# A change to a kernel

A Trainium2 kernel in raw Bass. Each change is traced through the code before it is run; then its result is given, and at the end why.

## The inputs

From the reference program:

~~~python
D_MODEL = 1024
BATCH = 1
SEQ = 256
DEPTH = 1
CHUNK = 64
N_META = 16
Q_BLOCK = 128
N_PAD = Q_BLOCK - N_META
PREFIX = N_PAD + N_META
MIX_WIDTH = D_MODEL
RET_HEADS = 4
RET_DV = (MIX_WIDTH // 2) // RET_HEADS
RET_DK = RET_DV // 2
FOX_HEADS = 8
FOX_DH = (MIX_WIDTH // 2) // FOX_HEADS
D_FF = 2816
CONV_W = 3
ROPE_BASE = 10000.0
EPS = 1e-6
NEG = -1e30
RET_QK = RET_HEADS * RET_DK
RET_V = RET_HEADS * RET_DV
FOX_W = FOX_HEADS * FOX_DH
SPLIT_POINTS = (RET_QK, 2 * RET_QK, 2 * RET_QK + RET_V, 2 * RET_QK + 2 * RET_V,
                2 * RET_QK + 2 * RET_V + FOX_W, 2 * RET_QK + 2 * RET_V + 2 * FOX_W,
                2 * RET_QK + 2 * RET_V + 3 * FOX_W)
IN_WIDTH = 2 * RET_QK + 2 * RET_V + 3 * FOX_W + FOX_HEADS
DEPTH_2 = 2
SB_HEADS = 8
SB_HEAD_DIM = 64
SB_WIDTH = SB_HEADS * SB_HEAD_DIM
CONV_CH = D_MODEL // 2
CONV_K = 31
NORM_EPS = 1e-6
LN_EPS = 1e-5
IN_SIZES = [SB_WIDTH, SB_WIDTH, SB_WIDTH, CONV_CH, CONV_CH, D_MODEL, D_MODEL]
def setup_inputs(seed=0):
    out = dict(first_inputs(seed))
    for name, value in second_inputs(seed + 1).items():
        if name != "x":
            out[name + "_2"] = value
    return out
def setup_inputs(seed=0):
    import zlib
    import numpy as np
    out = dict(_drawn_inputs(seed))
    spreads = {}
    factors = {'ret_norm_g': 5.411,
     'ffn_norm_g': 3.419,
     'conv_b': 5.02,
     'conv_b_2': 3.576,
     'conv_ln_b_2': 6.626}
    for name, (base, spread) in spreads.items():
        noise = np.random.default_rng([zlib.crc32(name.encode()), seed]).standard_normal(out[name].shape)
        drawn = base * np.exp(spread * noise) if base else spread * noise
        out[name] = __import__('jax').numpy.asarray(drawn.astype(out[name].dtype))
    for name, factor in factors.items():
        out[name] = (out[name] * factor).astype(out[name].dtype)
    return out
~~~

## The kernel

This version passes the check below. Parts that the changes do not touch are left out, as marked.

~~~python
from contextlib import ExitStack
import numpy as np
import concourse.bass as bass
from concourse import mybir
F32 = mybir.dt.float32
F32R = mybir.dt.float32r
ALU = mybir.AluOpType
ACT = mybir.ActivationFunctionType
P = 128
D = 1024
DC = D // P
SEQ, META = 256, 16
T = META + SEQ
# ... lines 14 to 16 left out
RET_H, RET_DK, RET_DV, CHUNK = 4, 64, 128, 64
FOX_H, FOX_DH = 8, 64
# ... lines 19 to 23 left out
G_LAST, G_FIRST_LAST = 2 + 3 * LAYERS, 3 + 3 * LAYERS
PAD = 112
EPS, LN_EPS, NEG, HIDDEN = 1e-6, 1e-5, -1e30, -2.0 ** 103
S8 = DC * P
# ... lines 28 to 48 left out
PRM_G = 0
# ... lines 50 to 55 left out
PRM_LNB = PRM_LNG + LAYERS * CC
PRM_N = PRM_LNB + LAYERS * CC
o = 0
SC1 = {}
for name, n in [("later", T), ("mask", FOX_MASK), ("dist", RETW), ("cos", T), ("sin", T), ("prob", 2 * FOX_W),
                ("probT", 2 * FOX_W), ("decay", 2 * RETW), ("qz", CC * P), ("wff", DC * FOX_H), ("wffg", DC * FOX_H),
                ("fbias", 1), ("lf", 3 * P), ("mx", 6), ("nmx", 4), ("rsum", 4), ("rinv", 4)]:
    SC1[name] = (o, n)
    o += n
# ... lines 65 to 70 stand in the diff
for name, n in [("kpad", CC * 384), ("u", CC * (CONV_K - 1 + T)), ("y", CC * T), ("keep", 2 * SBW),
                ("attn", 2 * SBW)]:
    SC2[name] = (o, n)
    o += n
# ... lines 75 to 100 left out
FOX_AT = [6, 8, 10, 12, 14]
# ... lines 102 to 104 left out
FV, FQ, FK, RQ, RK, RV, RG = 0, 4, 5, 12, 14, 16, 20
ROTQ, ROTK, RET_O, RET_DECAY, RET_SQ = 0, 2, 12, 4, 8
SPARE_SUM, SPARE_MASK = 8, 9
VV, QQ, GSB, GCV = 0, 4, 8, 16
def build(nc, hT, meta2, w8, w11, wff, fbias, prm_d, cst1_d, cst_d, outT):
    ctx = ExitStack()
    with ctx:
        def sb(name, shape, dt=F32):
            return ctx.enter_context(nc.sbuf_tensor(name, shape, dt))
        def sem(name):
            return ctx.enter_context(nc.semaphore(name))
        raw = sb("raw", [P, 4, S11])
        whi = sb("whi", [P, 4, S11], F32R)
        wlo = sb("wlo", [P, 4, S11], F32R)
        h = sb("h", [P, DC, T])
        xh = sb("xh", [P, DC, T], F32R)
        xl = sb("xl", [P, DC, T], F32R)
        ax = sb("ax", [P, FC, 2, T], F32R)
        ah, al = ax[:, :, 0, :], ax[:, :, 1, :]
        proj = sb("proj", [P, 24, T])
# ... lines 125 to 131 left out
        acc = sb("acc", [P, T])
        sq = sb("sq", [P, 2, T])
        rinv = sb("rinv", [P, T])
# ... lines 135 to 139 left out
        def s1(name):
            a, n = SC1[name]
            return scr[:, a:a + n]
# ... lines 143 to 145 left out
        later, fmask, dist, cos, sin = (s1(x) for x in ("later", "mask", "dist", "cos", "sin"))
        fmaskr = ax[:, SPARE_MASK:SPARE_MASK + 2, :, :].rearrange("p c s t -> p (c s t)")[:, 0:FOX_MASK]
        csumr = ax[0:P, SPARE_SUM, 0, :]
        prob, probT, decay_a = (s1(x).rearrange("p (b n) -> p b n", b=2) for x in ("prob", "probT", "decay"))
        prob_tail = s1("prob")[:, 0:T]
        qz = s1("qz").rearrange("p (c n) -> p c n", c=CC)
        decay_b = proj[:, RET_DECAY:RET_DECAY + 4, :].rearrange("p c t -> p (c t)")[:, 0:2 * RETW].rearrange("p (b n) -> p b n", b=2)
# ... lines 153 to 159 stand in the diff
        u = s2("u").rearrange("p (c n) -> p c n", c=CC)
        y = s2("y").rearrange("p (c n) -> p c n", c=CC)
        keep, attn = (s2(x).rearrange("p (b n) -> p b n", b=2) for x in ("keep", "attn"))
        gate = s2("gate").rearrange("p (b n) -> p b n", b=2)
# ... lines 164 to 167 left out
        W = [ctx.enter_context(nc.psum_tensor(f"W{i}", [P, 512], F32)) for i in range(4)]
        XP = ctx.enter_context(nc.psum_tensor("XP", [P, 2, 512], F32))
        XQ = ctx.enter_context(nc.psum_tensor("XQ", [P, 2, 512], F32))
        X = [XP[:, 0, :], XP[:, 1, :], XQ[:, 0, :], XQ[:, 1, :]]
        fox_out = XQ[:, :, FOX_W:]
        tail_out = XQ[:, 1, FOX_W:].rearrange("p (c h q) -> p c h q", c=CC, h=2)
        raw_landed = [sem(f"raw_landed{j}") for j in range(4)]
        hi_ready = [sem(f"hi_ready{j}") for j in range(4)]
        lo_ready = [sem(f"lo_ready{j}") for j in range(4)]
        mm_done = sem("mm_done")
        evac_done = sem("evac_done")
        xh_ready, xl_ready = sem("xh_ready"), sem("xl_ready")
        sq_ready, acc_done = sem("sq_ready"), sem("acc_done")
        acc_zero = sem("acc_zero")
        stat_mm, var_ready, sqrt_ready, r_ready = (sem(x) for x in ("stat_mm", "var_ready", "sqrt_ready", "r_ready"))
        conv_ready, act_ready = sem("conv_ready"), sem("act_ready")
        prod_ready, half_added = sem("prod_ready"), sem("half_added")
# ... lines 185 to 202 stand in the diff
        gain_step, gain_ready = sem("gain_step"), sem("gain_ready")
        fin_zero, fin_sq, fin_add, fin_mm, fin_var, fin_sqrt, fin_ready, fin_h = (
            sem(x) for x in ("fin_zero", "fin_sq", "fin_add", "fin_mm", "fin_var", "fin_sqrt", "fin_ready", "fin_h"))
        meta_sq, meta_sum, meta_h, meta_hi, meta_lo = (
            sem(x) for x in ("meta_sq", "meta_sum", "meta_h", "meta_hi", "meta_lo"))
        wo_half = sem("wo_half")
        glu_sig, u_ready, conv_step = (sem(x) for x in ("glu_sig", "u_ready", "conv_step"))
        v2_mm, v2_ready = sem("v2_mm"), sem("v2_ready")
        z_mm, soft_step, keep_ready, cum_mm, attn_ready, o_mm, o_hi, o_lo, hide_ready, tap_first = (
            sem(x) for x in ("z_mm", "soft_step", "keep_ready", "cum_mm", "attn_ready", "o_mm", "o_hi", "o_lo",
                             "hide_ready", "tap_first"))
        ln_step, ln_sum, ln_mm, ln_cent, ln_sq, ln_var, ln_sqrt, ln_rcp, ln_norm, ln_silu, s_hi, s_lo = (
            sem(x) for x in ("ln_step", "ln_sum", "ln_mm", "ln_cent", "ln_sq", "ln_var", "ln_sqrt", "ln_rcp", "ln_norm",
                             "ln_silu", "s_hi", "s_lo"))
        sig_ready, mix_ready, mix_hi, mix_lo = (
            sem(x) for x in ("sig_ready", "mix_ready", "mix_hi", "mix_lo"))
        out_ready, out_sent = sem("out_ready"), sem("out_sent")
# ... lines 220 to 229 left out
        def _(sp):
            def load(g, src, j, cols, first=False):
                if not first:
                    sp.wait_ge(hi_ready[j], g)
                    sp.wait_ge(lo_ready[j], g)
                sp.dma_start(raw[:, j, 0:cols], src).then_inc(raw_landed[j], 16)
            def slab8(n):
                return w8[bass.ds(n, 1), :, :].rearrange("a p c -> p (a c)")
            def slab11(n):
                return w11[bass.ds(n, 1), :, :].rearrange("a p c -> p (a c)")
            def loads(n, g, slab, first_slab, cols):
# ... lines 241 to 252 stand in the diff
            load(0, slab8(3), 3, S8, first=True)
            sp.dma_start(scr[:, 0:SC1_CONST], cst1_d).then_inc(c1_landed, 16)
            sp.dma_start(m2[:, :, :], meta2).then_inc(m2_landed, 16)
            sp.dma_start(prm[:, PRM_CW1:], prm_d[:, PRM_CW1:]).then_inc(taps_landed, 16)
            loads(N_QKV1 - 1, 1, slab8, W8_QKV1 + 4, S8)
            loads(N_WO, G_WO1, slab8, W8_WO1, S8)
            loads(N_UP, G_UP1, slab8, W8_UP1, S8)
            loads(N_DN, G_DN1, slab11, 0, S11)
            with sp.Fori(0, LAYERS) as l:
                g, n8, n11 = G_LAYER + PER_LAYER * l, W8_LAYER + W8_PER * l, W11_LAYER + W11_PER * l
                loads(N_UP, g + L_UPA, slab8, n8 + W8_UPA, S8)
# ... lines 264 to 271 left out
            for m in range(0, DC, 2):
                sp.wait_ge(out_ready, m + 2)
                sp.dma_start(outT[:, m:m + 2, :], h[:, m:m + 2, META:T]).then_inc(out_sent, 16)
            sp.wait_ge(out_sent, 16 * DC // 2)
        @block.gpsimd
        def _(pool):
            def lo(g, j, cols):
                pool.wait_ge(hi_ready[j], g + 1)
                pool.tensor_tensor(wlo[:, j, 0:cols], raw[:, j, 0:cols], whi[:, j, 0:cols].bitcast(F32),
                                   ALU.subtract).then_inc(lo_ready[j], 1)
            def los(n, g, kind):
                cols, slots = kind
                with pool.Fori(0, n) as i:
                    for j in slots:
                        lo(g + i, j, cols)
# ... lines 287 to 294 stand in the diff
            pool.tensor_copy(selr[:, :], ident[0:P, 0:FOX_H]).then_inc(sel_step, 1)
            pool.wait_ge(sel_step, 1)
            pool.tensor_copy(selr[FOX_LO, :], ident[FOX_LO, FOX_LO]).then_inc(sel_step, 1)
            pool.wait_ge(sel_step, 2)
            pool.tensor_copy(tailr[:, :].rearrange("p (h q) -> p h q", h=FOX_H),
                             selr[:, :].bitcast(F32).rearrange("p (h q) -> p h q", q=1).to_broadcast(
                                 [P, FOX_H, T - 2 * P])).then_inc(mask_ready, 1)
            pool.memset(qz[:, :, :], 0.0).then_inc(qz_zero, 1)
            pool.wait_ge(c1_landed, 16)
# ... lines 304 to 316 left out
        def _(act):
            def hi(g, j, cols, first=False):
                act.wait_ge(raw_landed[j], 16 * g + 16)
                if not first:
                    act.wait_ge(mm_done, 4 * g + j - 3)
                act.activation(whi[:, j, 0:cols], raw[:, j, 0:cols], ACT.Copy).then_inc(hi_ready[j], 1)
            def hi_ahead(g, j, own, nxt):
                dg, slot, cols, _ = ahead(j, own, nxt)
# ... lines 325 to 331 left out
            def square(p, m, b, t=0):
                act.activation(sq[:, b, t:], h[:, bass.ds(m, 1), t:], ACT.Square).then_inc(sq_ready, 1)
            def ffn_up(g, f, p, own, nxt, conv=False, t=0, fin=False):
                ta = T_A if conv else t
                def group(i, own, nxt, first=False):
                    for j in range(4):
# ... lines 338 to 342 left out
                        if j % 2 == 0 and conv:
                            act.wait_ge(evac_done, 4 * (g + i) + j + 1)
                            act.activation(actv[:, b, t:], gate[:, b, t:T], ACT.Identity,
                                           scale=prm[:, bass.ds(PRM_CW1 + CONV_W * c, 1)],
                                           bias=prm[:, bass.ds(PRM_CB1 + c, 1)]).then_inc(cv_first, 1)
# ... lines 348 to 416 left out
            def first_out_proj(g, p, t):
# ... lines 418 to 428 left out
                tail(5)
                hi_ahead(g + 1, 2, K8D, K8D)
                hi_ahead(g + 1, 3, K8D, K8D)
# ... lines 432 to 448 stand in the diff
                act.activation(vT[0:r, b, :], X[bank][0:r, :], ACT.Copy).then_inc(vt_ready, 1)
            def tail_query(c):
                act.wait_ge(evac_done, FQ + 2 * c + 1)
                act.wait_ge(qz_zero, 1)
                for half in range(2):
                    p0, q0, w = 64 * half, 2 * (T - 2 * P) * c + (T - 2 * P) * half, T - 2 * P
                    act.activation(qz[p0:p0 + 64, c, q0:q0 + w], proj[p0:p0 + 64, FQ + 2 * c, 2 * P:T],
                                   ACT.Copy).then_inc(qz_ready, 1)
# ... lines 457 to 466 left out
            def fox_probT(i):
                act.wait_ge(ft_mm, i + 1)
                if i == TAIL:
                    act.activation(probT[:, 0, :], X[2][:, 0:FOX_W], ACT.Copy).then_inc(ft_ready, 1)
                else:
                    act.activation(probT, XQ[:, :, 0:FOX_W], ACT.Copy).then_inc(ft_ready, 1)
            def fox_hi(i):
                act.wait_ge(fo_mm, i + 1)
                if i == TAIL:
                    for half in range(2):
                        p0 = 64 * half
                        act.activation(ah[p0:p0 + 64, CC:DC, 2 * P:T], tail_out[p0:p0 + 64, :, half, :],
                                       ACT.Copy).then_inc(fo_hi, 1)
                else:
                    act.activation(ah[:, CC + i, 0:2 * P].rearrange("p (b n) -> p b n", b=2), fox_out,
                                   ACT.Copy).then_inc(fo_hi, 1)
            def ret_decay(hd):
                if hd == 0:
                    act.wait_ge(c1_landed, 16)
# ... lines 486 to 489 left out
            def ret_vT(hd):
# ... lines 491 to 493 left out
                act.activation(vT2[:, hd, :], X[2][:, 0:3 * P], ACT.Copy).then_inc(rt_ready, 1)
            def ret_square(hd):
                act.wait_ge(ro_mm, hd + 1)
                act.activation(proj[:, RET_O + hd, :], X[3][:, 0:T], ACT.Copy).then_inc(ro_copy, 1)
# ... lines 498 to 504 stand in the diff
                if s == TURN_V + 1:
                    for b, bank in enumerate((0, 1, 3)):
                        values_on_tokens(b, bank)
                if RET_T < s <= RET_T + RET_H:
                    ret_vT(s - RET_T - 1)
                hi_ahead(s // 4, s % 4, K8A, K8A)
                if s == 2:
# ... lines 512 to 521 stand in the diff
                    tail_query(FOX_AT.index(s))
                if s - 4 in FOX_AT:
                    fox_hi(FOX_AT.index(s - 4))
                if s in (RET_S - 1, RET_S):
# ... lines 526 to 529 left out
                if RET_V < s <= RET_V + RET_H:
# ... lines 531 to 535 left out
            act.wait_ge(evac_done, 4 * N_QKV1)
            act.activation(proj[:, RG:RG + 4, :], proj[:, RG:RG + 4, :], ACT.Silu).then_inc(rg_ready, 1)
            hi_ahead(G_WO1, 1, K8D, K8D)
            for hd in range(RET_H):
                act.wait_ge(ro_ready, hd + 1)
                act.activation(ah[:, hd, :], proj[:, RET_O + hd, :], ACT.Copy).then_inc(ro_hi, 1)
# ... lines 542 to 546 left out
            def mixer(g, l, p, t):
                def first_tap(c):
                    act.wait_ge(u_ready, CC * l + c + 1)
                    act.activation(y[:, c, :], u[:, c, 0:T], ACT.Identity,
                                   scale=prm[:, PRM_CW2 + CC * CONV_K * l + CONV_K * c:PRM_CW2 + CC * CONV_K * l + CONV_K * c + 1],
                                   bias=prm[:, PRM_CB2 + CC * l + c:PRM_CB2 + CC * l + c + 1]).then_inc(tap_first, 1)
# ... lines 553 to 609 left out
                for c in range(CC):
                    act.wait_ge(ln_norm, CC * l + c + 1)
                    act.activation(y[:, c, :], y[:, c, :], ACT.Silu, scale=prm[:, PRM_LNG + CC * l + c:PRM_LNG + CC * l + c + 1],
                                   bias=prm[:, PRM_LNB + CC * l + c:PRM_LNB + CC * l + c + 1]).then_inc(ln_silu, 1)
# ... lines 614 to 640 left out
        def _(dve):
            def lo_ahead(g, j, own, nxt):
                dg, slot, cols, pools = ahead(j, own, nxt)
                if slot not in pools:
                    dve.wait_ge(hi_ready[slot], g + dg + 1)
                    dve.tensor_tensor(wlo[:, slot, 0:cols], raw[:, slot, 0:cols], whi[:, slot, 0:cols].bitcast(F32),
                                      ALU.subtract).then_inc(lo_ready[slot], 1)
            def norm_factor(p, t=0, fin=False):
                dve.wait_ge(stat_mm, p + 1)
                dve.tensor_scalar(rinv[:, t:], X[3][:, t:T], 1.0 / D, EPS * EPS if fin else EPS, ALU.mult,
                                  ALU.add).then_inc(var_ready, 1)
                if fin:
                    dve.wait_ge(fin_mm, 1)
                    dve.tensor_scalar(fin_r[:, T_B:], X[2][:, T_B:T], 1.0 / D, EPS, ALU.mult, ALU.add).then_inc(fin_var, 1)
                dve.wait_ge(sqrt_ready, p + 1)
                dve.reciprocal(rinv[:, t:], rinv[:, t:]).then_inc(r_ready, 1)
            def scaled(out, bank, n, t=0):
                dve.wait_ge(mm_done, n)
                return dve.tensor_tensor(out, W[bank][:, t:T], rinv[:, t:], ALU.mult)
            def take_lo(p, m, t=0):
                dve.wait_ge(xh_ready, split_base(p) + m + 1)
                dve.scalar_tensor_tensor(xl[:, bass.ds(m, 1), t:], h[:, bass.ds(m, 1), t:],
                                         prm[:, bass.ds(PRM_G + 8 * p + m, 1)],
                                         xh[:, bass.ds(m, 1), t:].bitcast(F32), ALU.mult, ALU.subtract).then_inc(xl_ready, 1)
            def add_square(p, m, b, t=0, first=False):
                dve.wait_ge(sq_ready, 8 * p + m + 1)
# ... lines 667 to 673 stand in the diff
                                         ALU.mult, ALU.add).then_inc(evac_done, slabs)
            def residual_halves(m, bank, n, coef, r):
                dve.wait_ge(mm_done, n)
                dve.scalar_tensor_tensor(h[:, bass.ds(m, 1), T_B:], W[bank][:, 0:T - T_B], coef, h[:, bass.ds(m, 1), T_B:],
                                         ALU.mult, ALU.add).then_inc(half_added, 1)
                dve.wait_ge(half_added, DC * r + m + 1)
                dve.scalar_tensor_tensor(h[:, bass.ds(m, 1), T_B:], W[bank][:, T - T_B:], coef, h[:, bass.ds(m, 1), T_B:],
                                         ALU.mult, ALU.add).then_inc(evac_done, 2)
            def residual_tail(p, m, b, n, t):
                dve.wait_ge(evac_done, n)
# ... lines 684 to 686 left out
            def clear_sum():
                dve.memset(acc[:, :], 0.0).then_inc(acc_zero, 1)
            def ffn_up(g, f, p, own, nxt, conv=False, t=0, fin=False):
                ta, tb = T_A if conv else t, t
                early = 2 if own[1] else 1
                def group(i, own, nxt, first=False):
                    for j in range(4):
# ... lines 694 to 697 left out
                        if j % 2 == 0:
                            scaled(gate[:, b, 2 + ta:T + 2], j, n, ta).then_inc(evac_done, 1)
# ... lines 700 to 757 left out
            def gains():
                last, first = (prm[:, PRM_G + DC * k:PRM_G + DC * k + DC] for k in (G_FIRST_LAST, 2))
# ... lines 760 to 808 left out
            def first_out_proj(g, p, t):
                def add(m):
# ... lines 811 to 830 left out
                add(5)
# ... lines 832 to 834 left out
                add(6)
                lo_ahead(g + 1, 2, K8D, K8D)
                tail(6)
                add(7)
                lo_ahead(g + 1, 3, K8D, K8D)
                tail(7)
# ... lines 841 to 860 stand in the diff
                return BLK[b][1] - BLK[b][0]
            def forget_gates():
# ... lines 863 to 874 stand in the diff
                for b in range(3):
                    both = X[2][0:rows(b), FOX_H * b:FOX_H * b + FOX_H].rearrange("p (r n) -> p r n", r=1)
                    dve.tensor_scalar(lf_s[0:rows(b), b, 0:5:4, :], both.to_broadcast([rows(b), 2, FOX_H]),
                                      -1.0 / FOX_DH ** -0.5, None, ALU.mult).then_inc(lf_ready, 1)
            def forget_parts():
                dve.wait_ge(c_mm, 1)
                dve.tensor_copy(csumr, X[2][0:P, 0:T]).then_inc(c_ready, 1)
                dve.wait_ge(c_ready, 1)
                dve.tensor_tensor(csumr[FOX_LO, :], X[2][FOX_LO, 0:T], csumr[FOX_LO, :].bitcast(F32),
                                  ALU.subtract).then_inc(c_ready, 1)
# ... lines 885 to 897 left out
            def fox_probs(i):
                dve.wait_ge(fl_exp, 4 * i + (1 if i == TAIL else 4))
                dve.reciprocal(rsinv, rsum).then_inc(fp_step, 1)
# ... lines 901 to 904 left out
                for b, cols in enumerate((FOX_A, FOX_B)):
                    w = P * (b + 1)
                    dve.tensor_tensor(prob[:, :, cols], prob[:, :, cols], rsinv[:, :, b:b + 1].to_broadcast([P, 2, w]),
                                      ALU.mult).then_inc(fp_ready, 1)
            def fox_lo(i):
                if i == TAIL:
                    for half in range(2):
                        p0 = 64 * half
                        dve.wait_ge(fo_hi, FOX_PAIRS + half + 1)
                        dve.tensor_tensor(al[p0:p0 + 64, CC:DC, 2 * P:T], tail_out[p0:p0 + 64, :, half, :],
                                          ah[p0:p0 + 64, CC:DC, 2 * P:T].bitcast(F32), ALU.subtract).then_inc(fo_lo, 1)
                    return
                dve.wait_ge(fo_hi, i + 1)
# ... lines 918 to 935 stand in the diff
                d, n = decays[i], RET_AT[2]
                for half in range(2):
                    dve.scalar_tensor_tensor(d[0:T - 2 * P, half, n:RETW], ret_last(half), RET_DK ** -0.5,
                                             d[0:T - 2 * P, half, n:RETW], ALU.mult, ALU.mult).then_inc(rs_ready, 1)
                dve.scalar_tensor_tensor(d[:, :, 0:n], XP[:, :, 0:n], RET_DK ** -0.5, d[:, :, 0:n], ALU.mult,
# ... lines 941 to 954 stand in the diff
                    dve.wait_ge(r_ready, 1)
                if s == TURN_V:
                    forget_tokens()
                if s == TURN_V + 1:
                    forget_parts()
                if s - 2 in FOX_AT:
                    fox_probs(FOX_AT.index(s - 2))
                if s - 1 in FOX_AT:
                    fox_max(FOX_AT.index(s - 1))
                if RET_S < s <= RET_S + 2:
# ... lines 965 to 971 stand in the diff
                    forget_logs()
                if s > RET_SUM:
# ... lines 974 to 994 stand in the diff
            ffn_down(G_DN1, 2, K8S, 1.0, T_B, two_norms=True)
            dve.wait_ge(zero_set, 2)
            def mixer(g, l, p, t):
                def taps(s):
                    for c, k, own, before in TAPS[s]:
# ... lines 1000 to 1004 left out
                        dve.scalar_tensor_tensor(y[:, c, :], u[:, c, k:k + T], w, y[:, c, :], ALU.mult,
                                                 ALU.add).then_inc(conv_step, 1)
                def keeps(c):
                    dve.wait_ge(soft_step, 3 * (CC * l + c) + 3)
                    dve.scalar_tensor_tensor(keep, XP[:, :, 0:SBW], 0.0, keep, ALU.max, ALU.add).then_inc(keep_ready, 1)
                def out_lo(c):
                    dve.wait_ge(o_hi, CC * l + c + 1)
                    dve.tensor_tensor(al[:, c, :], X[2][:, 0:T], ah[:, c, :].bitcast(F32), ALU.subtract).then_inc(o_lo, 1)
                ga = g + N_MIX
                for s in range(4 * N_MIX):
# ... lines 1015 to 1020 left out
                    if s == LN_FROM:
                        dve.wait_ge(conv_step, TAP_N * (l + 1))
                        dve.tensor_tensor(acc[:, :], y[:, 0, :], y[:, 1, :], ALU.add).then_inc(ln_step, 1)
# ... lines 1024 to 1122 left out
        def _(pe):
# ... lines 1124 to 1126 left out
            def slab(g, j, rhs, out, at=0, start=True, stop=True, each=None):
                pe.wait_ge(lo_ready[j], g + 1)
                for k, (mh, ml) in enumerate(rhs):
# ... lines 1130 to 1134 left out
                    ins = pe.matmul(out, wlo[:, j, w], mh, start=False, stop=stop and k == len(rhs) - 1,
                                    skip_group_check=True)
# ... lines 1137 to 1141 left out
            X_RHS = x_rhs()
# ... lines 1143 to 1145 left out
            def project(g, j, rhs, each=None, behind=3, t=0):
                emptied(4 * g + j - behind)
                slab(g, j, rhs, W[j][:, t:T], each=each).then_inc(mm_done, 1)
# ... lines 1149 to 1192 left out
            def ffn_down(g, f, t=0):
                def group(i, first=False):
                    for j in range(4):
# ... lines 1196 to 1198 left out
                        if t == T_B:
                            halves(g + i, j, f, half, j - half, first and j < 2).then_inc(mm_done, 1)
                            continue
                        slab(g + i, j, a_rhs(t)[half * HALF:(half + 1) * HALF], W[j - half][:, t:T], start=half == 0,
                             stop=half == 1, each=(al_ready, FC * f + half * HALF, 0) if first and j < 2 else None).then_inc(mm_done, 1)
                group(0, first=True)
                with pe.Fori(1, N_DN) as i:
                    group(i)
            def out_proj(g, rhs, ready, behind=(3, 3, 3, 3), t=0):
                first_pair(g, (rhs, rhs), ready, behind, t=(t, t))
                for n in range(2, 4 * N_WO):
                    project(g + n // 4, n % 4, rhs, behind=behind[n] if n < 4 else 3, t=t)
            def mm(out, lhsT, rhs, start):
                return pe.matmul(out, lhsT, rhs, start=start, stop=True, skip_group_check=True)
            def turn(out, c, src, b):
                a, e = BLK[b]
# ... lines 1215 to 1226 stand in the diff
                    ins = mm(X[2][0:e - a, FOX_H * b:FOX_H * b + FOX_H], ff_s[:, a:e], ident[0:FOX_H, 0:FOX_H], b == 0)
                ins.then_inc(lt_mm, 1)
            def forget_sums():
                pe.wait_ge(lf_ready, 3)
                pe.wait_ge(c1_landed, 16)
                for b, (a, e) in enumerate(BLK):
                    ins = mm(X[2][0:P, a:T], lf_s[0:e - a, b, :, :].rearrange("p r n -> p (r n)"),
                             later[0:e - a, 0:T - a], b == 0)
                ins.then_inc(c_mm, 1)
            def fox_logits(c):
                if c == 0:
                    pe.wait_ge(vt_ready, 3)
                    pe.wait_ge(c_ready, 2)
# ... lines 1240 to 1243 left out
                pe.wait_ge(evac_done, FK + 2 * c + 1)
# ... lines 1245 to 1289 left out
            def tail_values():
                pe.wait_ge(ft_ready, FOX_PAIRS + 1)
                w = 2 * (T - 2 * P)
                for c in range(CC):
                    for b in range(3):
                        r = BLK[b][1] - BLK[b][0]
                        ins = mm(X[3][:, FOX_W + w * c:FOX_W + w * c + w], vT[0:r, b, P * c:P * c + P],
                                 probT[0:r, 0, P * b + w * c:P * b + w * c + w], b == 0)
                ins.then_inc(fo_mm, 1)
            def ret_turn(hd):
                pe.wait_ge(evac_done, RV + hd + 1)
                if hd == 0:
                    pe.wait_ge(ft_ready, FOX_PAIRS + 1)
                else:
                    pe.wait_ge(rt_ready, hd)
                    pe.wait_ge(rs_ready, 3 if hd == 1 else 6)
                for b, (a, e) in enumerate(BLK):
# ... lines 1307 to 1313 stand in the diff
                    pe.wait_ge(rs_ready, 3)
                    pe.wait_ge(rt_ready, 1)
                for b in range(3):
                    a, e = BLK[b]
                    w = T - RET_FROM[b]
                    for part in range(2):
                        for half in range(2):
                            p0 = 32 * (2 * i + half)
                            out = X[half][0:e - a, RET_AT[b]:RET_AT[b] + w] if b < 2 else ret_last(half)
                            ins = mm(out, proj[p0:p0 + 32, ROTK + part, a:e], proj[p0:p0 + 32, ROTQ + part, RET_FROM[b]:T],
                                     b != 1 and part == 0)
                ins.then_inc(rs_mm, 1)
            def ret_values(hd):
# ... lines 1327 to 1333 left out
                for b in range(3):
                    r = BLK[b][1] - BLK[b][0]
                    ins = mm(X[3][:, RET_FROM[b]:T], vT2[0:r, hd, P * b:P * b + P],
                             decays[hd // 2][0:r, hd % 2, RET_AT[b]:RET_AT[b] + T - RET_FROM[b]], b == 0)
                ins.then_inc(ro_mm, 1)
            def ret_sums(hd):
                pe.wait_ge(ro_sq, hd + 1)
# ... lines 1341 to 1347 stand in the diff
                    mm(X[0][:, 0:T], vT[:, 0, 0:P], vT[:, 0, 0:T], True)
# ... lines 1349 to 1359 stand in the diff
                    forget_sums()
                    pe.wait_ge(evac_done, FV + CC)
                    for b, bank in enumerate((0, 1, 3)):
                        for c in range(CC):
                            ins = turn(X[bank], c, proj[:, FV + c, :], b)
                        ins.then_inc(vt_mm, 1)
                if s in FOX_AT[:FOX_PAIRS]:
                    fox_logits(FOX_AT.index(s))
                if s == FOX_AT[TAIL]:
# ... lines 1369 to 1391 left out
            for c in range(4):
                ins = slab(G_WO1, 2 + c // 2, ret, W[c][:, T_A:T], at=CC * (c % 2), start=False,
                           each=(ro_lo, 0, 0) if c == 0 else None)
# ... lines 1395 to 1500 left out
def branch_slabs(w):
    cols = chunk_cols(0, DC)
# ... lines 1503 to 1505 left out
def constants():
# ... lines 1507 to 1523 left out
    half = RET_DK // 2
# ... lines 1525 to 1527 left out
    first = np.concatenate([later, mask, dist, np.cos(ang), np.sin(ang)], 1)
    return first.astype(np.float32), every.astype(np.float32)
def kernel(**inputs):
# ... lines 1531 to 1538 left out
    cols = chunk_cols(0, DC)
# ... lines 1540 to 1544 left out
    for l in range(LAYERS):
        for f in ("ffn1", "ffn2"):
            up = [tiles(w, c) for c in chunk_cols(0, FC) for w in (a[f + "_w_gate_2"][l], a[f + "_w_up_2"][l])]
            if f == "ffn2":
                w = a["w_in_2"][l]
                cols = (interleaved(chunk_cols(1536, 4), chunk_cols(2048, 4)) + chunk_cols(1024, 4)
# ... lines 1551 to 1566 left out
    first, every = constants()
# ... lines 1568 to 1587 left out
~~~

## The check

Each version is built for the chip and then run in the instruction-level simulator with its race detector on. The run must end, and the outputs must be finite and agree with the reference within bounds. A version can fail by a data race, a semaphore race, a deadlock, NaN or inf, wrong values, a read of memory that it has not written, or a refusal by the build. The simulator fills memory that was never written with NaN and refuses most reads of bytes that still belong to an earlier tile. The race detector takes semaphore waits and drains, with what follows from them, as order. Queue order serves between TensorE's matmuls and transposes, except in the row-tile case below; on another engine it does not order a compute instruction's write after an earlier compute instruction's read, whatever the distance. It also counts as data races, when nothing orders them, two engines on one PSUM bank and 32-partition quadrant, reads included; two matmuls from different row tiles of one tiling mode into one bank and quadrant; and two Pool instructions in which different Q7 cores both read or both write the same 16 partitions, the cores being counted from each operand's start partition. A wait on an engine's compute instruction covers its earlier compute instructions. Most reads of SBUF or PSUM bytes last written under another tensor's name are refused, padding included.

## Change 1, to the kernel above

~~~diff
--- before.py
+++ after.py
@@ -65,6 +65,7 @@
 SC1_N = o
 SC1["ff"] = (SC1["decay"][0], T)
 SC1["fe"] = (SC1["decay"][0] + T, T)
+SC1["fm"] = (SC1["decay"][0] + 2 * T, T)
 SC1_CONST = SC1["prob"][0]
 o = 0
 SC2 = {}
@@ -153,7 +154,7 @@
         decays = [decay_a, decay_b]
         vT2 = vT[:, :, :].rearrange("p b n -> p (b n)").rearrange("p (h n) -> p h n", h=RET_H)
         wff_s, wffg = (s1(x).rearrange("p (k n) -> p k n", k=DC) for x in ("wff", "wffg"))
-        ff_s, fe_s, fb_s = (s1(x)[0:FOX_H, :] for x in ("ff", "fe", "fbias"))
+        ff_s, fe_s, fm_s, fb_s = (s1(x)[0:FOX_H, :] for x in ("ff", "fe", "fm", "fbias"))
         lf_s = s1("lf").rearrange("p (b r n) -> p b r n", b=3, r=P // FOX_H)
         mx, nmx, rsum, rsinv = (s1(x).rearrange("p (b n) -> p b n", b=2) for x in ("mx", "nmx", "rsum", "rinv"))
         kpad = s2("kpad").rearrange("p (c n) -> p c n", c=CC)
@@ -185,18 +186,19 @@
         ah_ready, al_ready = sem("ah_ready"), sem("al_ready")
         cv_first, cv_step = sem("cv_first"), sem("cv_step")
         zero_set, warm_set = sem("zero_set"), sem("warm_set")
+        half_landed, hi_half, lo_half = sem("half_landed"), sem("hi_half"), sem("lo_half")
         h_landed = [sem(f"h_landed{i}") for i in range(DC // 2)]
         prm_landed, taps_landed, cst_landed, c1_landed, m2_landed, ff_landed = (
             sem(x) for x in ("prm_landed", "taps_landed", "cst_landed", "c1_landed", "m2_landed", "ff_landed"))
-        wffg_ready, ff_mm, ff_step, ff_abs, ff_log, lt_mm, lf_ready, c_mm, c_ready = (
-            sem(x) for x in ("wffg_ready", "ff_mm", "ff_step", "ff_abs", "ff_log", "lt_mm", "lf_ready", "c_mm", "c_ready"))
+        wffg_ready, ff_mm, ff_step, ff_log, lt_mm, lf_ready, c_mm, c_ready = (
+            sem(x) for x in ("wffg_ready", "ff_mm", "ff_step", "ff_log", "lt_mm", "lf_ready", "c_mm", "c_ready"))
         vt_mm, vt_ready, rt_mm, rt_ready = (sem(x) for x in ("vt_mm", "vt_ready", "rt_mm", "rt_ready"))
         mask_ready, sel_step, qz_zero, qz_ready, lf_zero = (
             sem(x) for x in ("mask_ready", "sel_step", "qz_zero", "qz_ready", "lf_zero"))
         fl_mm, fl_max, fl_exp, fp_step, fp_ready, ft_mm, ft_ready, fo_mm, fo_hi, fo_lo, fl_step = (
             sem(x) for x in ("fl_mm", "fl_max", "fl_exp", "fp_step", "fp_ready", "ft_mm", "ft_ready", "fo_mm",
                              "fo_hi", "fo_lo", "fl_step"))
-        rot_step, rot_ready = sem("rot_step"), sem("rot_ready")
+        rot_scale, rot_step, rot_ready = sem("rot_scale"), sem("rot_step"), sem("rot_ready")
         rs_mm, rd_ready, rs_ready, ro_mm, ro_copy, ro_sq, rv_mm, rvar_ready, rsqrt_ready, rn_step, rg_ready, ro_ready, ro_hi, ro_lo = (
             sem(x) for x in ("rs_mm", "rd_ready", "rs_ready", "ro_mm", "ro_copy", "ro_sq", "rv_mm", "rvar_ready",
                              "rsqrt_ready", "rn_step", "rg_ready", "ro_ready", "ro_hi", "ro_lo"))
@@ -241,12 +243,21 @@
                 with sp.Fori(0, n) as i:
                     for j in range(4):
                         load(g + i, slab(first_slab + 4 * i + j), j, cols)
-            load(0, slab8(0), 0, S8, first=True)
+            def load_half(j, half):
+                cols = slice(half * S8 // 2, (half + 1) * S8 // 2)
+                sp.dma_start(raw[:, j, cols], slab8(j)[:, cols]).then_inc(raw_landed[j] if half else half_landed, 16)
+            def load_h(i):
+                sp.dma_start(h[:, 2 * i:2 * i + 2, :], hT[:, 2 * i:2 * i + 2, :]).then_inc(h_landed[i], 16)
+            load_half(0, 0)
             sp.dma_start(prm[:, 0:PRM_CW1], prm_d[:, 0:PRM_CW1]).then_inc(prm_landed, 16)
-            for i in range(DC // 2):
-                sp.dma_start(h[:, 2 * i:2 * i + 2, :], hT[:, 2 * i:2 * i + 2, :]).then_inc(h_landed[i], 16)
-            load(0, slab8(1), 1, S8, first=True)
+            load_h(0)
+            load_half(0, 1)
+            load_h(1)
             sp.dma_start(wff_s, wff).then_inc(ff_landed, 16)
+            load_h(2)
+            load_h(3)
+            load_half(1, 0)
+            load_half(1, 1)
             sp.dma_start(fb_s, fbias).then_inc(ff_landed, 16)
             load(0, slab8(2), 2, S8, first=True)
             sp.dma_start(cst[:, :], cst_d).then_inc(cst_landed, 16)
@@ -287,8 +298,7 @@
             def first_los(g):
                 for j in SHARED:
                     lo(g, j, S8)
-            for j in range(2, 4):
-                lo(0, j, S8)
+            lo(0, 3, S8)
             pool.wait_ge(cst_landed, 16)
             pool.tensor_copy(identr[:, :], ident).then_inc(hide_ready, 1)
             pool.tensor_copy(hider[:, :], hide).then_inc(hide_ready, 1)
@@ -432,17 +442,28 @@
                 tail(6)
                 tail(7)
             act.preload_act_table_set("sqrt_and_others")
-            hi(0, 0, S8, first=True)
+            def hi_part(j, half):
+                cols = slice(half * S8 // 2, (half + 1) * S8 // 2)
+                if half:
+                    act.wait_ge(raw_landed[j], 16)
+                else:
+                    act.wait_ge(half_landed, 16 * j + 16)
+                act.activation(whi[:, j, cols], raw[:, j, cols], ACT.Copy).then_inc(hi_ready[j] if half else hi_half, 1)
+            hi_part(0, 0)
             act.wait_ge(prm_landed, 16)
             for m in range(DC):
+                if m == 2:
+                    hi_part(0, 1)
                 act.wait_ge(h_landed[m // 2], 16)
                 split_x(0, m)
-            for j in (1, 2):
-                hi(0, j, S8, first=True)
+            hi_part(1, 0)
+            hi_part(1, 1)
+            hi(0, 2, S8, first=True)
+            act.wait_ge(mm_done, 1)
             for m in range(DC):
                 if m >= 2:
                     act.wait_ge(acc_done, m - 1)
-                square(0, m, m % 2)
+                act.activation(X[m % 2][:, 0:T], h[:, m, :], ACT.Square).then_inc(sq_ready, 1)
             def values_on_tokens(b, bank):
                 act.wait_ge(vt_mm, b + 1)
                 r = BLK[b][1] - BLK[b][0]
@@ -498,7 +519,7 @@
                 act.activation(proj[:, RET_SQ + hd, :], X[3][:, 0:T], ACT.Square).then_inc(ro_sq, 1)
             def ret_sqrt(hd):
                 act.wait_ge(rvar_ready, hd + 1)
-                act.activation(proj[:, RET_SQ + hd, :], proj[:, RET_SQ + hd, :], ACT.Sqrt).then_inc(rsqrt_ready, 1)
+                act.activation(X[hd % 2][:, 0:T], X[hd % 2][:, 0:T], ACT.Sqrt).then_inc(rsqrt_ready, 1)
             for s in range(4 * N_QKV1):
                 if s - 3 in FOX_AT:
                     fox_probT(FOX_AT.index(s - 3))
@@ -512,10 +533,12 @@
                     sqrt_stat(0)
                     act.preload_act_table_set("natural_log_exp_and_others")
                 if s == 3:
-                    act.wait_ge(ff_abs, 1)
+                    act.wait_ge(ff_step, 1)
+                    act.activation(fe_s, ff_s, ACT.Abs, bias=fb_s).then_inc(ff_log, 1)
+                    act.wait_ge(ff_log, 1)
                     act.activation(fe_s, fe_s, ACT.Exp, scale=-1.0).then_inc(ff_log, 1)
-                    act.wait_ge(ff_log, 1)
-                    act.activation(fe_s, fe_s, ACT.Ln, bias=1.0).then_inc(ff_log, 1)
+                    act.wait_ge(ff_log, 2)
+                    act.activation(X[3][0:FOX_H, 0:T], fe_s, ACT.Ln, bias=1.0).then_inc(ff_log, 1)
                 if s - 1 in FOX_AT:
                     fox_exp(FOX_AT.index(s - 1))
                 if s in FOX_AT[:FOX_PAIRS]:
@@ -667,7 +690,8 @@
                 dve.wait_ge(acc_zero, p + 1)
                 if not first:
                     dve.wait_ge(acc_done, 8 * p + m)
-                dve.tensor_tensor(acc[:, t:], acc[:, t:], sq[:, b, t:], ALU.add).then_inc(acc_done, 1)
+                src = X[b][:, 0:T] if isinstance(p, int) and p == 0 else sq[:, b, t:]
+                dve.tensor_tensor(acc[:, t:], acc[:, t:], src, ALU.add).then_inc(acc_done, 1)
             def residual(p, m, bank, n, slabs, coef, t):
                 dve.wait_ge(mm_done, n)
                 dve.scalar_tensor_tensor(h[:, bass.ds(m, 1), t:], W[bank][:, t:T], coef, h[:, bass.ds(m, 1), t:],
@@ -841,20 +865,30 @@
             dve.memset(vT[:, 0, :], 0.0).then_inc(warm_set, 1)
             clear_sum()
             dve.memset(s1("lf"), 0.0).then_inc(lf_zero, 1)
-            def first_lo(j):
-                dve.wait_ge(hi_ready[j], 1)
-                dve.tensor_tensor(wlo[:, j, 0:S8], raw[:, j, 0:S8], whi[:, j, 0:S8].bitcast(F32),
-                                  ALU.subtract).then_inc(lo_ready[j], 1)
-            first_lo(0)
+            def lo_part(j, half):
+                cols = slice(half * S8 // 2, (half + 1) * S8 // 2)
+                if half:
+                    dve.wait_ge(hi_ready[j], 1)
+                else:
+                    dve.wait_ge(hi_half, j + 1)
+                dve.tensor_tensor(wlo[:, j, cols], raw[:, j, cols], whi[:, j, cols].bitcast(F32),
+                                  ALU.subtract).then_inc(lo_ready[j] if half else lo_half, 1)
+            lo_part(0, 0)
             dve.wait_ge(prm_landed, 16)
             for m in range(DC):
+                if m == 2:
+                    lo_part(0, 1)
                 dve.wait_ge(h_landed[m // 2], 16)
                 take_lo(0, m)
-            first_lo(1)
             dve.wait_ge(ff_landed, 32)
             dve.tensor_tensor(wffg[:, :, :], wff_s[:, :, :],
                               prm[:, PRM_G:PRM_G + DC].rearrange("p (k n) -> p k n", n=1).to_broadcast([P, DC, FOX_H]),
                               ALU.mult).then_inc(wffg_ready, 1)
+            lo_part(1, 0)
+            lo_part(1, 1)
+            dve.wait_ge(hi_ready[2], 1)
+            dve.tensor_tensor(wlo[:, 2, 0:S8], raw[:, 2, 0:S8], whi[:, 2, 0:S8].bitcast(F32),
+                              ALU.subtract).then_inc(lo_ready[2], 1)
             for m in range(DC):
                 add_square(0, m, m % 2, first=m == 0)
             def rows(b):
@@ -863,12 +897,11 @@
                 dve.wait_ge(ff_mm, 1)
                 dve.tensor_tensor(ff_s, X[2][0:FOX_H, 0:T], rinv[0:FOX_H, :], ALU.mult).then_inc(ff_step, 1)
                 dve.wait_ge(ff_step, 1)
-                dve.tensor_scalar(ff_s, ff_s, fb_s, None, ALU.add).then_inc(ff_step, 1)
+                dve.tensor_scalar(fm_s, ff_s, fb_s, 0.0, ALU.add, ALU.min).then_inc(ff_step, 1)
+            def forget_logs():
+                dve.wait_ge(ff_log, 3)
                 dve.wait_ge(ff_step, 2)
-                dve.scalar_tensor_tensor(fe_s, ff_s, -1.0, ff_s, ALU.mult, ALU.max).then_inc(ff_abs, 1)
-            def forget_logs():
-                dve.wait_ge(ff_log, 2)
-                dve.scalar_tensor_tensor(ff_s, ff_s, 0.0, fe_s, ALU.min, ALU.subtract).then_inc(ff_step, 1)
+                dve.tensor_tensor(ff_s, fm_s, X[3][0:FOX_H, 0:T], ALU.subtract).then_inc(ff_step, 1)
             def forget_tokens():
                 dve.wait_ge(lt_mm, 1)
                 dve.wait_ge(lf_zero, 1)
@@ -918,18 +951,23 @@
                 dve.tensor_tensor(al[:, CC + i, 0:2 * P].rearrange("p (b n) -> p b n", b=2), fox_out,
                                   ah[:, CC + i, 0:2 * P].bitcast(F32).rearrange("p (b n) -> p b n", b=2),
                                   ALU.subtract).then_inc(fo_lo, 1)
-            def rotary(k, src, dst):
-                x1, x2 = proj[:, src, :], proj[:, src + 1, :]
-                t1, t2 = acc[:, :], sq[:, 0, :]
-                n = 4 * k
-                for a, b, op, out in ((cos, sin, ALU.subtract, dst), (sin, cos, ALU.add, dst + 1)):
-                    if n:
-                        dve.wait_ge(rot_ready, n // 2)
-                    dve.tensor_tensor(t1, x1, a, ALU.mult).then_inc(rot_step, 1)
-                    dve.tensor_tensor(t2, x2, b, ALU.mult).then_inc(rot_step, 1)
-                    n += 2
+            def rotary_scales():
+                dve.wait_ge(c1_landed, 16)
+                dve.tensor_tensor(sq[:, 0, :], cos, rinv[:, :], ALU.mult).then_inc(rot_scale, 1)
+                dve.tensor_tensor(sq[:, 1, :], sin, rinv[:, :], ALU.mult).then_inc(rot_scale, 1)
+            def rotary(k, s, dst):
+                a, part = W[s % 4][:, 0:T], proj[:, s, :]
+                by_cos, by_sin = sq[:, 0, :], sq[:, 1, :]
+                dve.wait_ge(mm_done, s + 1)
+                dve.wait_ge(rot_scale, 2)
+                dve.tensor_tensor(part, a, by_sin, ALU.mult).then_inc(rot_step, 1)
+                dve.tensor_tensor(a, a, by_cos, ALU.mult).then_inc(rot_step, 1)
+                if s % 2:
+                    n, w = 4 * k + 4, W[s % 4 - 1][:, 0:T]
+                    dve.wait_ge(rot_step, n - 1)
+                    dve.tensor_tensor(proj[:, dst, :], w, part, ALU.subtract).then_inc(rot_ready, 1)
                     dve.wait_ge(rot_step, n)
-                    dve.tensor_tensor(proj[:, out, :], t1, t2, op).then_inc(rot_ready, 1)
+                    dve.tensor_tensor(proj[:, dst + 1, :], a, proj[:, s - 1, :], ALU.add).then_inc(evac_done, 2)
             def ret_weights(i):
                 dve.wait_ge(rs_mm, i + 1)
                 dve.wait_ge(rd_ready, 2 * i + 2)
@@ -941,14 +979,14 @@
                                          ALU.mult).then_inc(rs_ready, 1)
             def ret_var(hd):
                 dve.wait_ge(rv_mm, hd + 1)
-                dve.tensor_scalar(proj[:, RET_SQ + hd, :], X[hd % 2][:, 0:T], 1.0 / RET_DV, EPS, ALU.mult,
+                dve.tensor_scalar(X[hd % 2][:, 0:T], X[hd % 2][:, 0:T], 1.0 / RET_DV, EPS, ALU.mult,
                                   ALU.add).then_inc(rvar_ready, 1)
             def ret_norm(hd):
                 dve.wait_ge(rsqrt_ready, hd + 1)
-                dve.reciprocal(proj[:, RET_SQ + hd, :], proj[:, RET_SQ + hd, :]).then_inc(rn_step, 1)
+                dve.reciprocal(X[hd % 2][:, 0:T], X[hd % 2][:, 0:T]).then_inc(rn_step, 1)
                 dve.wait_ge(rn_step, 2 * hd + 1)
                 dve.scalar_tensor_tensor(proj[:, RET_O + hd, :], proj[:, RET_O + hd, :], prm[:, PRM_RETG + hd:PRM_RETG + hd + 1],
-                                         proj[:, RET_SQ + hd, :], ALU.mult, ALU.mult).then_inc(rn_step, 1)
+                                         X[hd % 2][:, 0:T], ALU.mult, ALU.mult).then_inc(rn_step, 1)
             for s in range(4 * N_QKV1):
                 if s == 0:
                     norm_factor(0)
@@ -965,7 +1003,12 @@
                     ret_weights(s - RET_S - 1)
                 if s > RET_SUM:
                     ret_var(s - RET_SUM - 1)
-                scaled(proj[:, s, :], s % 4, s + 1).then_inc(evac_done, 1)
+                if RQ <= s < RV:
+                    rotary((s - RQ) // 2, s, ROTQ if s < RK else ROTK)
+                else:
+                    scaled(proj[:, s, :], s % 4, s + 1).then_inc(evac_done, 1)
+                if s == FOX_AT[0] + 3:
+                    rotary_scales()
                 if s == 2:
                     forget_gates()
                 if s == 3:
@@ -974,21 +1017,21 @@
                     ret_norm(s - RET_SUM - 1)
                 if s - 4 in FOX_AT:
                     fox_lo(FOX_AT.index(s - 4))
-                if s == RQ + 1:
-                    dve.wait_ge(evac_done, RQ + 2)
-                    rotary(0, RQ, ROTQ)
-                if s == RK + 1:
-                    dve.wait_ge(evac_done, RK + 2)
-                    rotary(1, RK, ROTK)
-            dve.wait_ge(rg_ready, 1)
-            for hd in range(RET_H):
+            def ret_gate(hd):
                 dve.wait_ge(rn_step, 2 * hd + 2)
                 dve.tensor_tensor(proj[:, RET_O + hd, :], proj[:, RET_O + hd, :], proj[:, RG + hd, :],
                                   ALU.mult).then_inc(ro_ready, 1)
-            for hd in range(RET_H):
+            def ret_lo(hd):
                 dve.wait_ge(ro_hi, hd + 1)
                 dve.tensor_tensor(al[:, hd, :], proj[:, RET_O + hd, :], ah[:, hd, :].bitcast(F32),
                                   ALU.subtract).then_inc(ro_lo, 1)
+            dve.wait_ge(rg_ready, 1)
+            ret_gate(0)
+            ret_gate(1)
+            for hd in range(RET_H):
+                ret_lo(hd)
+                if hd + 2 < RET_H:
+                    ret_gate(hd + 2)
             first_out_proj(G_WO1, 1, T_A)
             dve.wait_ge(taps_landed, 16)
             ffn_up(G_UP1, 0, 1, K8D, K11, conv=True, t=T_B)
@@ -1215,12 +1258,38 @@
                 if b < 2:
                     return pe.transpose(out[:, P * c:P * c + P], src[:, a:e], ident)
                 return mm(out[0:16, P * c:P * c + P], src[:, a:e], ident, c == 0)
-            def forget_logits():
+            def forget_logits(k):
                 pe.wait_ge(wffg_ready, 1)
+                pe.wait_ge(h_landed[k // 2], 16)
+                return mm(X[2][0:FOX_H, 0:T], wffg[:, k, :], h[:, k, :], k == 0)
+            def first_slab():
+                out = W[0][:, 0:T]
                 for k in range(DC):
-                    pe.wait_ge(h_landed[k // 2], 16)
-                    ins = mm(X[2][0:FOX_H, 0:T], wffg[:, k, :], h[:, k, :], k == 0)
-                ins.then_inc(ff_mm, 1)
+                    if k == 0:
+                        pe.wait_ge(lo_half, 1)
+                    if k == DC // 2:
+                        pe.wait_ge(lo_ready[0], 1)
+                    pe.wait_ge(xl_ready, k + 1)
+                    w = slice(k * P, k * P + P)
+                    pe.matmul(out, whi[:, 0, w], xh[:, k, :], start=k == 0, stop=False, skip_group_check=True)
+                    pe.matmul(out, whi[:, 0, w], xl[:, k, :], start=False, stop=False, skip_group_check=True)
+                    ins = pe.matmul(out, wlo[:, 0, w], xh[:, k, :], start=False, stop=k == DC - 1, skip_group_check=True)
+                    if k >= DC // 2:
+                        if k == DC - 1:
+                            ins.then_inc(mm_done, 1)
+                        forget_logits(k - DC // 2)
+            def second_slab():
+                for half in range(2):
+                    if half:
+                        pe.wait_ge(lo_ready[1], 1)
+                    else:
+                        pe.wait_ge(lo_half, 2)
+                    for k in range(half * DC // 2, (half + 1) * DC // 2):
+                        w = slice(k * P, k * P + P)
+                        pe.matmul(W[1][:, 0:T], whi[:, 1, w], xh[:, k, :], start=k == 0, stop=False, skip_group_check=True)
+                        pe.matmul(W[1][:, 0:T], whi[:, 1, w], xl[:, k, :], start=False, stop=False, skip_group_check=True)
+                        ins = pe.matmul(W[1][:, 0:T], wlo[:, 1, w], xh[:, k, :], start=False, stop=k == DC - 1, skip_group_check=True)
+                ins.then_inc(mm_done, 1)
             def forget_turn():
                 pe.wait_ge(ff_step, 3)
                 for b, (a, e) in enumerate(BLK):
@@ -1307,7 +1376,8 @@
                     ins = pe.transpose(X[2][0:e - a, P * b:P * b + P], proj[:, RV + hd, a:e], ident)
                 ins.then_inc(rt_mm, 1)
             def ret_scores(i):
-                pe.wait_ge(rot_ready, 4)
+                pe.wait_ge(rot_ready, 2)
+                pe.wait_ge(evac_done, RV)
                 if i == 0:
                     pe.wait_ge(fl_exp, 4 * FOX_PAIRS + 1)
                 else:
@@ -1341,7 +1411,7 @@
                 if hd < 2:
                     pe.wait_ge(rs_ready, 6)
                 else:
-                    pe.wait_ge(rvar_ready, hd - 1)
+                    pe.wait_ge(rn_step, 2 * hd - 2)
                 mm(X[hd % 2][:, 0:T], ones, proj[:, RET_SQ + hd, :], True).then_inc(rv_mm, 1)
             def keep_warm(n):
                 for _ in range(n):
@@ -1349,11 +1419,19 @@
             pe.wait_ge(warm_set, 1)
             keep_warm(WARM_UP)
             for s in range(4 * N_QKV1):
-                project(s // 4, s % 4, X_RHS, each=(xl_ready, 0, 0) if s == 0 else None)
+                if s == 0:
+                    first_slab()
+                elif s == 1:
+                    second_slab()
+                else:
+                    project(s // 4, s % 4, X_RHS)
                 if s == FORGET:
+                    forget_logits(4)
+                    forget_logits(5)
                     pe.wait_ge(cst_landed, 16)
                     stat(0)
-                    forget_logits()
+                    forget_logits(6)
+                    forget_logits(7).then_inc(ff_mm, 1)
                 if s == TURN_V - 1:
                     forget_turn()
                 if s == TURN_V:
~~~

### Trace

**1. Hunks, in order.**
- SC1 gains "fm" at decay+2T, width T. fm_s is its first 8 partitions.
- Semaphores: half_landed, hi_half, lo_half and rot_scale are added, and ff_abs is dropped.
- SP: slabs 0 and 1 load as two halves. First halves increment half_landed, second halves raw_landed[j]. The h loads interleave with them.
- Pool: lo(0,2) is removed.
- ACT: hi_part appears. Squares of phase 0 go to X[0]/X[1] after mm_done 1. The ret sqrt runs in X[hd%2]. Abs runs on ACT, and Ln writes X[3][0:8].
- DVE: add_square reads X for p=0. lo_part and slab 2's lo are added. Forget gates use fm_s. rotary works from W banks with sq as scales. The ret var and norm run in X. Gates and los are interleaved.
- PE: first_slab, second_slab and split forget_logits are added. ret_scores and ret_sums change their waits.

**2. fm space.** Decay holds 2*RETW columns, and fm ends at column 816 of it. RET_AT, RET_FROM and RETW are left out. With blocks starting at 0, 128 and 256, RETW would be 272+144+16=432, giving 864 columns. That is an estimate, not a printed fact. Lines in ret_decay are also left out.

**3. Half loads.** `.then_inc(raw_landed[j] if half else half_landed, 16)`.
- SP issues load_half(0,0), prm, h0, load_half(0,1), h1, wff, h2, h3, load_half(1,0) with no SP wait among them.
- ACT's first wait is `act.wait_ge(half_landed, 16 * j + 16)`, which is 16 for j=0. The other is 32 for j=1.
- Question: must slab 0's first half have landed when the count is 16? Two DMAs add to this one semaphore. The Trainium skill's DMA page says completion is not FIFO per issuing engine. It adds that two in-flight DMAs sharing a semaphore can fill each other's count, so each in-flight slot needs its own.
- Nothing holds load_half(1,0) until ACT has passed the 16. Its 16 increments, or a mix, can meet the wait for `raw[:, 0, 0:512]`.
- ff_landed also has two DMAs, but its wait is for the full 32. The h loads have one semaphore each. Only half_landed has an intermediate wait with both in flight. The wait for 16 is ambiguous.

**4. raw_landed[0] and [1].** Only the second halves add 16 in group 0, and the later load waits hi_ready[j]. hi_ready[j] rises after hi_part(j,1), which ACT issues after half 0, and waits on an instruction cover its earlier ones. lo_ready[j] covers DVE's reads likewise. Reuse of raw is ordered.

**5. Start-up cycle.**
- PE's first_slab needs lo_half 1 and xl_ready k+1. At k=4 it needs lo_ready[0]=1, which DVE issues at m==2.
- After k=4's products it needs wffg_ready. DVE gives that after xl_ready 8 and ff_landed 32, and SP issues both those DMAs unconditionally.
- ACT's squares wait mm_done 1, which comes at k=7. DVE's add_square follows lo_part(1,·) and lo of slab 2, fed by ACT's hi before that wait. No cycle appears. lo_ready[2] now has DVE as its group 0 producer, replacing Pool's removed one.

**6. Squares in PSUM.** keep_warm wrote X[0]. mm_done 1 is later on PE, so that write is covered. Square m=2 waits acc_done 1, when DVE has read X[0]. The two engines alternate between banks X[0] and X[1]. fp32 is a legal PSUM write, and add_square takes one PSUM input.

**7. Forget chain.** DVE writes ff_s (ff_step 1), ACT's Abs waits for it, and Exp and Ln wait ff_log 1 and 2. Ln writes X[3] after DVE's rinv read, since ff_step 1 is later on DVE. forget_logs waits ff_log 3 and ff_step 2, and the latter orders the rewrite of ff_s after DVE's own read. forget_turn needs ff_step 3, and the later values turn into X[3] follows it on PE. This chain is ordered. X[2] gets logits k=0..7 with start only at k=0, and stat uses another bank.

**8. Rotary, s=12.**
- `dve.tensor_tensor(part, a, by_sin, ALU.mult)` reads W[0].
- `dve.tensor_tensor(a, a, by_cos, ALU.mult)` then overwrites W[0] in place.
- Question: is there a wait between? mm_done 13 and rot_scale 2 both precede the first instruction, and the rot_step n-1 wait comes only at odd s, after the writes. For a DVE write after an earlier DVE read, queue order does not count in this check. The pair is an unordered write after read, repeated at s=13, 14 and 15.

**9. Rotary counts.** For k=0, s=12 and 13 make rot_step 4. The wait for 3 covers W[0]·cos and part 13, and the wait for 4 covers W[1]·cos. evac_done rises by 2 at s=13. project(16) asks for `4 * g + j - 3` = 13 evacuations and project(15) asks for 12, so the late +2 causes no stall: project(13) asks for 10. At s=12 evac_done is 12, and 14 after s=13. ret_scores waits rot_ready 2 plus evac_done RV=16, covering both destinations.

**10. Ret norm.** PE's ret_sums(2) waits rn_step 2, which is the final multiply of hd 0, so X[0] is free. ACT sqrt waits rvar_ready, and reciprocal waits rsqrt_ready. In-place use is chained. For gates and los, ro_ready 1 and 2 precede ret_lo(0), and gate 2 precedes ret_lo(2), so no cycle appears.

**11. Weighing.** Two faults stand: the half_landed wait, which unordered DMA completions can meet, and, by the rule as printed, the DVE write over W[s%4] with no wait after its read. Both lie on every run. The half_landed wait is ACT's first load-dependent wait, long before rotary at s=12, so the forecast is that a semaphore race is reported first. A data race in rotary is the alternative.

Verdict before the run: it fails with a semaphore race (chance of passing: 7 in 100).

### Result

The version failed with a semaphore race.

~~~text
SemaphoreRace: SP (I-60) increments semaphore 133:half_landed from 16 to 32 and is not ordered after Activation (I-824)'s wait for it >= 16, which can be met by SP (I-52) (incremented it to 16) and also by this update: on hardware the wait may pass after either.
~~~

## Trying a fix

Step 3 found it: I-52 and I-60 are load_half(0, 0) and load_half(1, 0), I-824 the wait of hi_part(0, 0). Each first half needs its own semaphore. For step 8's unordered overwrite of W[s % 4] a rot_step wait is also supplied here.

~~~diff
--- before.py
+++ after.py
@@ -187,5 +187,6 @@
         cv_first, cv_step = sem("cv_first"), sem("cv_step")
         zero_set, warm_set = sem("zero_set"), sem("warm_set")
-        half_landed, hi_half, lo_half = sem("half_landed"), sem("hi_half"), sem("lo_half")
+        half_landed = [sem(f"half_landed{j}") for j in range(2)]
+        hi_half, lo_half = sem("hi_half"), sem("lo_half")
         h_landed = [sem(f"h_landed{i}") for i in range(DC // 2)]
         prm_landed, taps_landed, cst_landed, c1_landed, m2_landed, ff_landed = (
@@ -246,5 +247,5 @@
             def load_half(j, half):
                 cols = slice(half * S8 // 2, (half + 1) * S8 // 2)
-                sp.dma_start(raw[:, j, cols], slab8(j)[:, cols]).then_inc(raw_landed[j] if half else half_landed, 16)
+                sp.dma_start(raw[:, j, cols], slab8(j)[:, cols]).then_inc(raw_landed[j] if half else half_landed[j], 16)
             def load_h(i):
                 sp.dma_start(h[:, 2 * i:2 * i + 2, :], hT[:, 2 * i:2 * i + 2, :]).then_inc(h_landed[i], 16)
@@ -448,5 +449,5 @@
                     act.wait_ge(raw_landed[j], 16)
                 else:
-                    act.wait_ge(half_landed, 16 * j + 16)
+                    act.wait_ge(half_landed[j], 16)
                 act.activation(whi[:, j, cols], raw[:, j, cols], ACT.Copy).then_inc(hi_ready[j] if half else hi_half, 1)
             hi_part(0, 0)
@@ -962,4 +963,5 @@
                 dve.wait_ge(rot_scale, 2)
                 dve.tensor_tensor(part, a, by_sin, ALU.mult).then_inc(rot_step, 1)
+                dve.wait_ge(rot_step, 2 * (s - RQ) + 1)
                 dve.tensor_tensor(a, a, by_cos, ALU.mult).then_inc(rot_step, 1)
                 if s % 2:
~~~

Each half_landed semaphore now has one DMA and one wait for its full 16. The rotary waits ask for 1, 3, 5 and 7 at s = 12 to 15, each supplied by the DVE instruction just before, so they cannot deadlock and they order the in-place write. One semaphore more is used. The remaining risk lies in left-out lines: the writes to the decay area that holds fm_s, other uses of sq, and later writes to X[0] and X[1]. Chance of passing: 77 in 100.

The patched version passed the check.

The run confirms the patch as a whole, in the simulator and not on a chip. Separate `half_landed` semaphores cure the reported race and keep the split loads and their overlap. The rotary wait is a separate hunk. By the rule printed under "The check", queue order on DVE does not order a write after an earlier read, and this wait does. No run without it shows a report. `ff_landed` needs no mending, since its wait takes both DMAs' full 32.

## Why change 1 failed

A wait for at least a count is safe from a further increment that is ordered after the wait, or after the increments that the wait counted. The second half load is ordered after neither: issue order on SP does not order the completions. Before the change, slab 0 arrived by one DMA on `raw_landed[0]`, whose next load waits for `hi_ready[0]`.

A chip could be harmed. By the Trainium skill's DMA page, completion is not FIFO per issuing engine, and two in-flight DMAs can fill each other's count. ACT could then split a first half of slab 0 that has not fully landed. The seven DMAs in between do not order it (not run).

The trace in hindsight. The forecast was right, and step 3 decided it with "The wait for 16 is ambiguous".

Step 8 reads the lines rightly: no wait stands between the two rotary instructions. By the printed rule of the check the pair is unordered. No run reported it: the only report named `half_landed`. Step 11's "Two faults stand" therefore has one fault confirmed by a run.

Step 2's RETW of 432 is a marked guess on left-out lines. The pass bears out, for the simulator, what steps 5, 7, 9 and 10 found on cycles, order and counts, and it shows no harm from the space that step 2 left open.

To carry over. When several DMAs signal one semaphore, check every wait below the final total. A wait that asks for the full count of each DMA that it counts is safe if each later DMA is issued only after that wait has passed, or only after the increments that the wait counts have arrived. Otherwise give the later DMA its own semaphore, or wait for the full total.
